# A change to a kernel

A Trainium2 kernel in raw Bass. Each change is traced through the code before it is run; then its result is given, and at the end why.

## The inputs

From the reference program:

~~~python
D_MODEL = 1024
BATCH = 1
SEQ = 256
DEPTH = 1
DEC_BATCH = 8
DEC_SEQ = 4
PAST_LEN = 2048
PAGE_SIZE = 128
N_META = 16
EPS = 1e-6
NEG_INF = -1e30
A_HEADS = 8
A_KV_HEADS = 2
A_HEAD_DIM = 64
A_GROUP = A_HEADS // A_KV_HEADS
WINDOW = 128
ATTN_BLOCK = 128
ROPE_THETA = 500000.0
ROPE_DIM = A_HEAD_DIM // 4
META_PAD = ATTN_BLOCK - N_META
B_HEADS = 4
B_KEY_DIM = 64
B_VAL_DIM = 128
GATE_RANK = 16
GATE_NORMALIZER = 16.0
GLA_CHUNK = 64
PEER_HEADS = 8
PEER_KEYS = 128
PEER_EXPERTS = PEER_KEYS * PEER_KEYS
PEER_QDIM = 128
PEER_HALF = PEER_QDIM // 2
PEER_TOPK = 16
PEER_BLOCK = 256
A_Q_WIDTH = A_HEADS * A_HEAD_DIM
A_KV_WIDTH = A_KV_HEADS * A_HEAD_DIM
B_QK_WIDTH = B_HEADS * B_KEY_DIM
B_V_WIDTH = B_HEADS * B_VAL_DIM
PROJ_SIZES = (A_Q_WIDTH, A_KV_WIDTH, A_KV_WIDTH, B_QK_WIDTH, B_QK_WIDTH, B_V_WIDTH, B_V_WIDTH, GATE_RANK, D_MODEL, D_MODEL)
PROJ_COLS = sum(PROJ_SIZES)
kernel_name = 'hybrid_swa_gla_peer_step'
_drawn_inputs = setup_inputs
def setup_inputs(seed: int = 0) -> dict:
    key = jax.random.key(seed)
    ks = jax.random.split(key, 21)
    def nrm(k, shape, scale):
        return jax.random.normal(k, shape, jnp.float32) * scale
    return {
        'x_prompt': nrm(ks[0], (BATCH, SEQ, D_MODEL), 1.0),
        'x_sample': nrm(ks[1], (DEC_BATCH, DEC_SEQ, D_MODEL), 1.0),
        'cache_k_window': nrm(ks[2], (DEPTH, DEC_BATCH, WINDOW, A_KV_HEADS, A_HEAD_DIM), 1.0),
        'cache_v_window': nrm(ks[3], (DEPTH, DEC_BATCH, WINDOW, A_KV_HEADS, A_HEAD_DIM), 1.0),
        'state_gla': nrm(ks[4], (DEPTH, DEC_BATCH, B_HEADS, B_KEY_DIM, B_VAL_DIM), 0.5),
        'meta_tokens': nrm(ks[5], (N_META, D_MODEL), 1.0),
        'g_norm_mix': 1.0 + nrm(ks[6], (DEPTH, D_MODEL), 0.05),
        'w_in': nrm(ks[7], (DEPTH, D_MODEL, PROJ_COLS), D_MODEL ** -0.5),
        'w_gate_up': nrm(ks[8], (DEPTH, GATE_RANK, B_QK_WIDTH), GATE_RANK ** -0.5),
        'b_gate': nrm(ks[9], (DEPTH, B_QK_WIDTH), 0.1),
        'attn_sinks': nrm(ks[10], (DEPTH, A_HEADS), 0.5),
        'g_gla_norm': 1.0 + nrm(ks[11], (DEPTH, B_VAL_DIM), 0.05),
        'w_branch_a': nrm(ks[12], (DEPTH, A_Q_WIDTH, D_MODEL), A_Q_WIDTH ** -0.5),
        'w_branch_b': nrm(ks[13], (DEPTH, B_V_WIDTH, D_MODEL), B_V_WIDTH ** -0.5),
        'w_out': nrm(ks[14], (DEPTH, D_MODEL, D_MODEL), D_MODEL ** -0.5),
        'g_norm_ffn': 1.0 + nrm(ks[15], (DEPTH, D_MODEL), 0.05),
        'w_peer_q': nrm(ks[16], (DEPTH, D_MODEL, PEER_HEADS * PEER_QDIM), D_MODEL ** -0.5),
        'peer_sub_keys': nrm(ks[17], (DEPTH, PEER_HEADS, 2, PEER_KEYS, PEER_HALF), PEER_HALF ** -0.5),
        'peer_u': nrm(ks[18], (DEPTH, PEER_EXPERTS, D_MODEL), D_MODEL ** -0.5),
        'peer_v': nrm(ks[19], (DEPTH, PEER_EXPERTS, D_MODEL), PEER_HEADS ** -0.5),
        'g_norm_final': 1.0 + nrm(ks[20], (D_MODEL,), 0.05),
    }
def setup_inputs(seed=0):
    import zlib
    import numpy as np
    out = dict(_drawn_inputs(seed))
    spreads = {}
    factors = {'attn_sinks': 8.0}
    for name, (base, spread) in spreads.items():
        noise = np.random.default_rng([zlib.crc32(name.encode()), seed]).standard_normal(out[name].shape)
        drawn = base * np.exp(spread * noise) if base else spread * noise
        out[name] = __import__('jax').numpy.asarray(drawn.astype(out[name].dtype))
    for name, factor in factors.items():
        out[name] = (out[name] * factor).astype(out[name].dtype)
    return out
~~~

## The kernel

This version passes the check below. Parts that the changes do not touch are left out, as marked.

~~~python
from contextlib import ExitStack
import numpy as np
import concourse.bass as bass
from concourse import mybir
F32 = mybir.dt.float32
F32R = mybir.dt.float32r
I32 = mybir.dt.int32
U32 = mybir.dt.uint32
ALU = mybir.AluOpType
ACT = mybir.ActivationFunctionType
AX_X = mybir.AxisListType.X
P = 128
D = 1024
KT = D // P
SEQ, META, DEC_B, DEC_T = 256, 16, 8, 4
SAMP = DEC_B * DEC_T
PAST, META_PAD, WINDOW = 2048, 112, 128
AH, AKV, AD = 8, 2, 64
AG = AH // AKV
ROPE = AD // 4
THETA = 500000.0
BH, BK, BV = 4, 64, 128
CHUNK = 64
RANK = 16
PH, PK, TOPK = 8, 128, 16
# ... lines 26 to 30 left out
A, B, C = 0, 1, 2
# ... lines 32 to 34 left out
NT = 304
NO = 288
AB = 256
# ... lines 38 to 49 left out
def shape_constants():
# ... lines 51 to 88 left out
    half = 8 * np.arange(8)[:, None] + np.arange(P)[None] // 16
    e8 = (q[:, :, None] % 64 == half).reshape(P, -1).astype(np.float32)
    return np.concatenate([c[k] for k in CST] + [e8], 1)
SECOND_GATES = (4, 5, 6, 7, 0, 1, 2, 3)
def psum_jobs():
    jobs = [("gvecT", "v")]
# ... lines 95 to 105 left out
    jobs += [(f"scB.{j}", "v") for j in range(AG)]
    jobs += [("spT0", "v"), ("spT1", "v"), ("ga2", "a"), ("spv0", "v"), ("spv1", "v"), ("soT0", "v"), ("soT1", "v"),
             ("ga3", "a")]
# ... lines 109 to 119 stand in the diff
DRAINS = {k: [n for n, e in JOBS if e == k] for k in "vax"}
ORDINAL = {n: i + 1 for e in "vax" for i, n in enumerate(DRAINS[e])}
# ... lines 122 to 130 left out
TILE_OF = (C, A, A, A, A, B, B, B, B)
NQ = N_UNITS * GROUPS
SUM_BANK = {C: 4, A: 6, B: 4}
# ... lines 134 to 145 left out
SHARED = [(8, 1)[q // GROUPS] if q < 2 * GROUPS else 2 for q in range(NQ)]
SPREADS = [q for q in range(NQ) if q % GROUPS % SHARED[q] == 0]
# ... lines 148 to 157 stand in the diff
    return n + 1 if n == 0 else n + 2
FINALS = [(C, (0,)), (A, (0, 1, 2, 3)), (B, (0, 1)), (B, (2, 3))]
FULL_AT = [GROUPS, 5 * GROUPS, NQ - 16, NQ]
def route_at(n):
    return 40 + 16 * (n - 2)
# ... lines 163 to 176 stand in the diff
for _n in range(2, N_UNITS):
    if _n > 2:
# ... lines 179 to 182 left out
WORK.sort(key=lambda w: w[2])
WORK_AT = {w[0]: i for i, w in enumerate(WORK)}
WORK_DRAINS = {e: [w[0] for w in WORK if w[1] == e] for e in "va"}
# ... lines 186 to 192 stand in the diff
PIECES = {w[0]: pieces_of(w[0], w[2]) for w in WORK}
def pieces_from(q):
# ... lines 195 to 197 left out
def hybrid_step(nc, x_prompt, x_sample, cache_k, cache_v, state_gla, meta_tokens, g_mix, w_in, w_gate_up, b_gate,
                sinks, g_gla, w_a, w_b, w_out, g_ffn, w_pq, sub_keys, peer_uv, g_final, cst_in,
                y_prompt, y_sample, nk_prompt, nv_prompt, ns_prompt, nk_sample, nv_sample, ns_sample):
    with ExitStack() as ctx:
        def row_bytes(shape):
            return -(-4 * int(np.prod(shape[1:])) // 32) * 32
        def place(at, *tensors):
            found = []
            for name, shape, *dt in tensors:
                found.append(nc.alloc_sbuf_tensor_at(name, shape, *(dt or [F32]), offset=at))
                at += row_bytes(shape)
            assert at <= SB_END, (tensors[-1], at)
            return found, at
        def sem(name):
            return ctx.enter_context(nc.semaphore(name))
        ps = ctx.enter_context(nc.psum_tensor("ps", [P, 8, 512], F32))
        (cst, x, hT, gvec, gT, stat, xqc, gq, gfq, cstat, fst, keys), at = place(
            SB_BASE, ("cst", [P, CST_COLS]), ("x", [P, 2, D]), ("hT", [P, KT, NT]), ("gvec", [19, P]), ("gT", [P, 19]),
            ("stat", [P, 4, 4]), ("xqc", [P, 256]), ("gq", [P, 256]), ("gfq", [P, 256]),
            ("cstat", [P, 4]), ("fst", [P, 3, 4, 4]), ("keys", [P, PH, P]))
        (junk,), _ = place(at - 4096, ("junk", [P, 4, 256]))
        e8raw = junk[:, :, :].rearrange("p a b -> p (a b)")
        yat_at = at
        (yaT, ybT, mT, ring), room_at = place(at, ("yaT", [P, AG, NO]), ("ybT", [P, BH, NO]), ("mT", [P, KT, AB]),
                                              ("ring", [P, RING, 4096]))
# ... lines 223 to 225 left out
        (hrow, xc), _ = place(l_end, ("hrow", [P, 3, D]), ("xc", [P, D]))
        (kcT, vc, kt, ket, qs, so, pss), h_at = place(
            g_at, ("kcT", [P, DEC_B, P]), ("vc", [P, DEC_B, P]), ("kt", [P, 2, NT]), ("ket", [P, 2, NT]),
            ("qs", [P, 2, P]), ("so", [P, 2, P]), ("pss", [P, 2, 160]))
        (qsz,), _ = place(g_at, ("qsz", [P, BH, DEC_B, SAMP]))
# ... lines 231 to 243 stand in the diff
                            ("st", 5120), ("vb", 6144), ("ke", 3072), ("vblk", 4096), ("eb", 2432), ("oss", 192),
                            ("mq", 2432), ("lrT", 1216), ("wgu", 1024)):
            marks[name] = at
            at += shape
        assert at == end, (at, end)
        (kc,), _ = place(marks["st"], ("kc", [P, DEC_B, P]))
# ... lines 250 to 263 stand in the diff
        (qp,), _ = place(marks["vb"] + 4096 + 2048, ("qp", [P, 2, P]))
        (e8, cand, pick, lists, idx, wT), at = place(
            at, ("e8", [P, 8, P], F32R), ("cand", [P, 2, TOPK * TOPK]), ("pick", [P, 2, TOPK, TOPK]),
            ("lists", [P, 4, 8, TOPK]), ("idx", [P, N_UNITS, GROUPS], I32), ("wT", [P, N_UNITS, GROUPS]))
        (wz_all, dots, acts, sv, si, sif, fv, fpos, fij, fijf, eij, rt, wsum), at = place(
            h_at + 16384, ("wz", [P, NS, 32]), ("dots", [P, NS]), ("acts", [P, 2, NS]), ("sv", [P, 2, 2, TOPK]),
            ("si", [P, 2, 2, TOPK], U32), ("sif", [P, 2, TOPK]), ("fv", [P, 2, TOPK]), ("fpos", [P, 2, TOPK], U32),
# ... lines 271 to 277 stand in the diff
        (uv2, uv3), _ = place(t_at[2], ("uv2", [P, 2 * D]), ("uv3", [P, 2 * D]))
        (hlb, uv4), _ = place(ring_at + 32768, ("hlb", [P, 2, D], F32R), ("uv4", [P, 2 * D]))
        (uv5, uv6), _ = place(t_at[0], ("uv5", [P, 2 * D]), ("uv6", [P, 2 * D]))
        (uv7,), _ = place(mt_at, ("uv7", [P, 2 * D]))
        (h2, hla), _ = place(t_at[1], ("h2", [P, 2, D]), ("hla", [P, 2, D], F32R))
        (gffn,), _ = place(yat_at, ("gffn", [P, D]))
# ... lines 284 to 290 left out
        def C_(name):
            at, w = CST_AT[name]
            return cst[:, at:at + w]
        ident = C_("ident")
# ... lines 295 to 300 left out
        quarters_landed, keys_landed, e8_landed, gffn_landed = (sem(k) for k in ("quarters_landed", "keys_landed",
                                                                                "e8_landed", "gffn_landed"))
        mixer_out = sem("mixer_out")
# ... lines 304 to 306 left out
        filled = sem("bank_filled")
        drained = {"v": sem("bank_drained_v"), "a": sem("bank_drained_a"), "x": sem("list_drained")}
        v_step = sem("v_step")
        a_step = sem("a_step")
        zeroed = sem("zeroed")
# ... lines 312 to 322 left out
        merged, c_merged, decayed = sem("merged"), sem("c_merged"), sem("decayed")
        x2_ready = sem("x2_ready")
# ... lines 325 to 331 stand in the diff
        work_drained = {"v": sem("work_drained_v"), "a": sem("work_drained_a")}
        spread, dotted, gelu_done, factored, wz_ready, combined = (sem(k) for k in (
            "spread", "dotted", "gelu_done", "factored", "wz_ready", "combined"))
        xq_ready, acc_read = sem("xq_ready"), sem("acc_read")
# ... lines 336 to 341 stand in the diff
            return ps[:, AT[job] % 8, :]
        def release(ins, job):
            ins.then_inc(drained[DRAINER[job]], 1)
        def need(eng, *names):
            for name in names:
                eng.wait_ge(drained[DRAINER[name]], ORDINAL[name])
# ... lines 348 to 352 left out
        def work_release(ins, job):
            ins.then_inc(work_drained[WORK[WORK_AT[job]][1]], 1)
        def work_need(eng, job):
            eng.wait_ge(work_drained[WORK[WORK_AT[job]][1]], WORK_ORDINAL[job])
# ... lines 357 to 361 left out
        def unit_dmas(unit):
# ... lines 363 to 374 left out
            at = dict(q=Q0, vb=VB0, gb=GB0, qkb=QB0, ga0=GA0, ga1=GA0 + 512, gr0=GR0, gr1=GR0 + 512)[unit]
            return [(full, w_in_v[:, :, at:at + 512])]
        landed_at, total = {}, [0] * 7
        for name, i, _ in UNITS:
# ... lines 379 to 384 left out
        def _(sp):
            for dst, src in ((gvec[0:8, :], g_mix[0].rearrange("(k p) -> k p", p=P)),
                             (gvec[8:16, :], g_ffn[0].rearrange("(k p) -> k p", p=P)),
                             (gvec[16:18, :], b_gate[0].rearrange("(k p) -> k p", p=P)), (gvec[18:19, :], g_gla)):
                sp.dma_start(dst, src).then_inc(gains_landed, 16)
            sp.dma_start(x[:, A, :], x_prompt[0, 0:128, :]).then_inc(x_in[A], 16)
            sp.dma_start(x[:, B, :], x_prompt[0, 128:256, :]).then_inc(x_in[B], 16)
            sp.dma_start(xc[0:SAMP, :], x_sample.rearrange("b t d -> (b t) d")).then_inc(x_in[C], 16)
            sp.dma_start(xc[SAMP:SAMP + META, :], meta_tokens).then_inc(x_in[C], 16)
# ... lines 394 to 401 stand in the diff
                    sp.wait_ge(mixer_out, 16 * 4)
                for dst, src in unit_dmas(unit):
                    sp.dma_start(dst, src).then_inc(unit_landed[i], 16)
                if unit == "ga0":
                    sp.wait_ge(roped, 3)
                    need(sp, "kv0", "kv1", "kv2")
                    for c0, prompt, sample in ((512, nk_prompt, nk_sample), (640, nv_prompt, nv_sample)):
                        sp.dma_start(prompt[0, 0].rearrange("s g d -> s (g d)"),
                                     qkv[:, B, c0:c0 + P]).then_inc(mixer_out, 16)
                        sp.dma_start(sample[0, :, WINDOW - DEC_T:WINDOW].rearrange("b t g d -> b t (g d)"),
                                     qkv[0:SAMP, C, c0:c0 + P]).then_inc(mixer_out, 16)
                if unit == "gb":
                    for c in range(4):
                        cols, lanes = slice(256 * c, 256 * c + 256), slice(32 * c, 32 * c + 32)
# ... lines 416 to 421 left out
                    sp.dma_start(keys[:, :, :].rearrange("n h (c d) -> n h c d", c=2),
                                 sub_keys[0].rearrange("h c n d -> n h c d")).then_inc(keys_landed, 16)
                if unit == "wq1":
                    sp.wait_ge(states_ready, 4 * 5)
                    for p in range(2):
                        sp.dma_start(ns_prompt[0, 0, 2 * p:2 * p + 2].rearrange("h d e -> (h d) e"),
                                     st[:, 4, p, :]).then_inc(mixer_out, 16)
                    need(sp, "us1.1")
                    for p in range(2):
                        sp.dma_start(ns_sample[0, :, 2 * p:2 * p + 2].rearrange("b h d e -> (h d) b e"),
                                     s0[:, p]).then_inc(mixer_out, 16)
                    sp.wait_ge(filled, AT["kk1"] + 1)
                    sp.dma_start(e8raw, cst_in[:, CST_COLS:CST_COLS + E8_COLS]).then_inc(e8_landed, 16)
            sp.dma_start(gffn[:, :], g_ffn[0:1, :].broadcast_to([P, D])).then_inc(gffn_landed, 16)
            for i, (t, parts) in enumerate(FINALS):
                sp.wait_ge(y_ready, i + 1)
                n, p0 = len(parts), parts[0]
                rows = y_sample.rearrange("b t d -> (b t) d") if t == C else y_prompt[0, 128 * t + 32 * p0:128 * t + 32 * (p0 + n)]
                for c in range(4):
                    cols, lanes = slice(256 * c, 256 * c + 256), slice(32 * c, 32 * c + 32)
                    sp.dma_start(rows[:, cols].rearrange("(q r) e -> r q e", q=n), xq[t][lanes, p0:p0 + n]
                                 ).then_inc(y_out[i], 16)
            sp.wait_ge(mixer_out, 16 * N_MIX_OUT)
            for i in range(len(FINALS)):
                sp.wait_ge(y_out[i], 16 * 4)
            sp.wait_ge(cache_copied, 16 * 2)
        @block.gpsimd
        def _(pool):
# ... lines 450 to 452 left out
            for dst, src in ((wgu[:, :], w_gate_up[0]),
                             (sinkb[:, :], sinks[0:1, :].broadcast_to([P, AH]))):
                pool.dma_start(dst, src).then_inc(small_landed, 16)
            for dst, src in ((kc[:, :, :], cache_k[0].rearrange("b s g d -> s b (g d)")),
# ... lines 457 to 459 left out
                pool.dma_start(dst, src).then_inc(cache_landed, 16)
# ... lines 461 to 464 left out
            for buf in (kz, qh, qs, qzs, pz, atm, ats):
                pool.memset(buf[:], 0.0).then_inc(zeroed, 1)
            pool.wait_ge(zeroed, 7)
            need(pool, "vb2")
            pool.wait_ge(cst_landed, 16)
            pool.wait_ge(filled, AT["spv1"] + 1)
            for m in range(BH):
# ... lines 472 to 478 stand in the diff
            pool.wait_ge(filled, AT["o1"] + 1)
            pool.memset(hlc[:, :].bitcast(F32), 0.0).then_inc(zeroed, 1)
            pool.wait_ge(c_normed, 1)
# ... lines 482 to 489 stand in the diff
                u, s = q // GROUPS, slot_of(q)
# ... lines 491 to 493 left out
                elif q == GROUPS + 16:
                    pool.wait_ge(listed, 3)
# ... lines 496 to 502 stand in the diff
                    pool.wait_ge(work_filled, WORK_AT["wB3"] + 1)
# ... lines 504 to 506 left out
                at = 16 * w + g
# ... lines 508 to 513 left out
        def _(pe):
            def open_(job):
                assert AT[job] == pe_at[0], (job, JOBS[pe_at[0]])
                pe_at[0] += 1
                if AT[job] >= 8:
                    need(pe, JOBS[AT[job] - 8][0])
                return ps[:, AT[job] % 8, :]
            pe_at = [0]
            def close(ins):
                ins.then_inc(filled, 1)
# ... lines 524 to 539 left out
            def turn_normed(t):
                pe.wait_ge(rows_normed, t + 1)
                r = ROWS[t]
                for half in range(2):
                    bank = open_(f"hT{t}.{half}").rearrange("p (k r) -> p k r", k=4)
                    for k in range(4):
                        c0 = (4 * half + k) * P
# ... lines 547 to 605 left out
            def second_gate(mt):
                unit_ready(pe, f"gr{mt // 4}")
                cols_of(f"gr{mt // 4}", f"gr{mt}", (mt % 4) * P, P, AB)
# ... lines 609 to 626 left out
            def branch(out, unit, mt, rows):
                w = slot(unit, 4)
                unit_ready(pe, unit)
                for j in range(4):
                    ins = pe.matmul(out, w[:, j, mt * P:mt * P + P], rows[:, j, 0:AB], start=(j == 0), stop=(j == 3))
                return ins
# ... lines 633 to 731 left out
            for h in range(BH):
                lanes = slice(SAMP * h, SAMP * h + SAMP)
                pe.matmul(bank[lanes, 0:BV], ats[:, h, :], vb[0:SAMP, C, h * BV:h * BV + BV], start=True, stop=False)
            for b in range(DEC_B):
                for h in range(BH):
                    lanes = slice(SAMP * h, SAMP * h + SAMP)
# ... lines 738 to 747 left out
            def sample_update(p):
                pe.wait_ge(decayed, 1)
                pe.wait_ge(vblk_ready, 2 * p + 2)
# ... lines 751 to 758 stand in the diff
                bank = open_(f"o{t}")
                need(pe, f"AT{t}")
# ... lines 761 to 769 left out
            def turn_read(t):
                bank = open_(f"ybT{t}").rearrange("p (j r) -> p j r", j=BH)
                need(pe, f"o{t}")
# ... lines 773 to 789 stand in the diff
            turn_read(A)
# ... lines 791 to 793 left out
            for m in range(2):
# ... lines 795 to 800 stand in the diff
            need(pe, "pqC")
# ... lines 802 to 823 stand in the diff
                for k in range(4):
# ... lines 825 to 833 left out
            def head_queries(bank, n):
                t, h0 = TILE_OF[n], 2 * ((n - 1) % 4)
# ... lines 836 to 841 left out
                for hh in range(2):
                    c0 = (h0 + hh) % 4 * P
# ... lines 844 to 847 left out
            def first_queries(bank, part):
# ... lines 849 to 852 left out
                for k in (2 * part, 2 * part + 1):
                    for hh in range(2):
                        ins = pe.matmul(bank[:, hh * P:hh * P + P], w[:, k, hh * P:hh * P + P],
                                        hT[:, k, COL[A]:COL[A] + P], start=(k == 0 and hh == 0), stop=True,
                                        skip_group_check=True)
# ... lines 858 to 871 stand in the diff
                q = SPREADS[k]
                t, g = TILE_OF[q // GROUPS], pick_of(q)[0]
                rows, v = (hlc[:, :], g % 4) if t == C else (hl[t][:, g // 8, :], g % 8)
# ... lines 875 to 889 left out
            def combine(q):
# ... lines 891 to 901 left out
                bank, c0 = SUM_BANK[t] + part // 2, part % 2 * 256
# ... lines 903 to 907 left out
            def out_quarter(out, t, i, part):
# ... lines 909 to 911 left out
                for k in range(4 * part, 4 * part + 4):
                    c0 = i % 2 * 256
# ... lines 914 to 916 left out
            def turn_rows(out, t, half):
                pe.wait_ge(rows_normed, 4 + t)
                bank = out.rearrange("p (k r) -> p k r", k=4)
                for k in range(4):
                    c0 = (4 * half + k) * P
                    ins = pe.transpose(bank[:, k, :], h2[:, t, c0:c0 + P], ident)
                return ins
            def turn_quarter(out, i):
                work_need(pe, f"wA{i}")
                for m in range(2):
                    c0 = 256 * i + m * P
# ... lines 928 to 978 left out
        def _(act):
            def drains(job):
                assert DRAINS["a"][a_at[0]] == job, (job, DRAINS["a"][a_at[0]])
                a_at[0] += 1
                return take(act, job)
            a_at, spare = [0], mT[:, 0:4, 0:256]
            def copy(out, in_, job):
                release(act.activation(out, in_, ACT.Copy), job)
# ... lines 987 to 990 left out
            def squares(t):
# ... lines 992 to 995 left out
                act.activation(spare[0:r], xrow[t][0:r, :].rearrange("p (a b) -> p a b", a=4), ACT.Square,
                               scale=D ** -0.5, accum_out=stat[0:r, t, 0:1]).then_inc(ssq_done, 1)
# ... lines 998 to 1043 left out
            def keep_gate(mt):
                copy(mT[:, mt, :], drains(f"ga{mt}")[:, 0:AB], f"ga{mt}")
            def quarter_gate(n, job):
                release(act.activation(sgq[:, n, :], drains(job)[:, 0:256], ACT.Sigmoid), job)
# ... lines 1048 to 1075 left out
            keep_gate(3)
            turn(B)
# ... lines 1078 to 1100 stand in the diff
                rms(oss[:, t, 2, :], oss[:, t, 0, :]).then_inc(o_root, 1)
            act.wait_ge(x2_ready, 1)
            act.activation(sgq[:, 0, :], xqc[:, :], ACT.Square, scale=D ** -0.5, accum_out=cstat[:, 0:1]
                           ).then_inc(c_ssq, 1)
            release(rms(cstat[:, 2:3], drains("sqC")[:, 0:1]), "sqC")
            def keep_second(mt):
                job = f"gr{mt}"
                release(act.activation(sgb[:, mt, :], drains(job)[:, 0:AB], ACT.Sigmoid), job)
            need(act, "ybT1")
            keep_second(SECOND_GATES[0])
# ... lines 1111 to 1117 stand in the diff
                for c in range(4):
                    ins = act.activation(hlc[64 * half:64 * half + 32, 256 * c:256 * c + 256],
                                         part[32 * c:32 * c + 32, :].bitcast(F32), ACT.Copy)
            ins.then_inc(h2_split, 1)
            def list_exp(n):
                act.wait_ge(fv_ready, lists_made(n))
                scale = stat[:, A, 3:4] if TILE_OF[n] == A else 1.0
                act.activation(rt[:, 2:4], rt[:, 2:4], ACT.Exp, scale=scale).then_inc(w_exp, 1)
# ... lines 1126 to 1130 left out
            def high_rows(t):
# ... lines 1132 to 1134 left out
                for half in range(2):
                    act.activation(hl[t][:, half, :], h2[:, t, :], ACT.Copy).then_inc(h2_high, 1)
# ... lines 1137 to 1140 left out
            def quarter_squares(i):
                work_need(act, f"wA{i}")
# ... lines 1143 to 1150 stand in the diff
            def weigh(q):
                u, s = q // GROUPS, q % NS
                g, w = pick_of(q)
                at = 16 * w + g
# ... lines 1155 to 1168 left out
                act.activation(wz[s], C_("slots")[:, 32 * (g % 4):32 * (g % 4) + 32], ACT.Copy,
                               scale=acts[:, 1, s:s + 1]).then_inc(wz_ready, 1)
            def keep_work(job):
# ... lines 1172 to 1176 left out
                if job[0] == "t":
                    for m in range(2):
                        k = 2 * n + m
                        ins = act.activation(hT[:, k, COL[A]:COL[A] + P], bank[:, m * P:m * P + P], ACT.Copy,
                                             scale=gT[:, 8 + k:9 + k])
# ... lines 1182 to 1242 left out
        def _(dve):
# ... lines 1244 to 1248 left out
            def drains(job):
                assert DRAINS["v"][v_at[0]] == job, (job, DRAINS["v"][v_at[0]])
                v_at[0] += 1
                return take(dve, job)
# ... lines 1253 to 1378 left out
            for b in range(DEC_B):
                c0 = (b % 4) * 32
# ... lines 1381 to 1403 left out
            for grp in range(2):
                job = f"spT{grp}"
                bank = drains(job)
                for b in range(4):
                    c0 = b * 32
# ... lines 1409 to 1414 left out
            for grp in range(2):
                job = f"soT{grp}"
                bank = drains(job)
                for g in range(AKV):
                    lanes = slice(g * AD, g * AD + AD)
                    c0 = 256 + grp * 16
                    out = yaT[lanes, :, c0:c0 + 16].rearrange("p j (b t) -> p j b t", t=DEC_T)
                    src = bank[lanes, 0:P].rearrange("p (b h t) -> p h b t", b=4, h=AH)[:, 4 * g:4 * g + 4]
# ... lines 1423 to 1425 left out
            for h in range(BH):
                src = qh[:, h, 256:288].unsqueeze(1).broadcast_to([P, DEC_B, SAMP])
                ins = dve.tensor_tensor(qsz[:, h], src, C_("batch").rearrange("p (b i) -> p b i", b=DEC_B), ALU.mult)
            ins.then_inc(qsz_ready, 1)
            for t in ORDER:
                job, r = f"AT{t}", OUTS[t]
                bank = drains(job)[0:r, 0:BH * r].rearrange("p (h i) -> p h i", h=BH)
# ... lines 1433 to 1435 left out
            last = [288 + META - 1, CHUNK - 1, 2 * CHUNK - 1, 3 * CHUNK - 1, 4 * CHUNK - 1]
            for n in range(5):
# ... lines 1438 to 1441 left out
                for p in range(2):
                    for hh in range(2):
                        lanes = slice(hh * BK, hh * BK + BK)
                        src = bank[lanes, p * 256 + hh * BV:p * 256 + hh * BV + BV]
# ... lines 1446 to 1456 left out
                dve.engine_nop().then_inc(states_ready, 1)
            job = "o2"
            bank = drains(job)
# ... lines 1460 to 1469 stand in the diff
            need(dve, "cga")
            job = "cza"
# ... lines 1472 to 1475 left out
            need(dve, "cgr")
# ... lines 1477 to 1482 stand in the diff
                    job = f"us{p}.{i}"
                    bank = drains(job).rearrange("p (b e) -> p b e", b=4)
                    part = s0[:, p, 4 * i:4 * i + 4, :]
                    release(dve.tensor_tensor(part, part, bank, ALU.add), job)
            def keep_read(t):
# ... lines 1488 to 1491 left out
                rows = yb[:, t, :].rearrange("r (h e) -> r h e", h=BH)
                release(dve.tensor_tensor(rows, bank.rearrange("r (h e) -> r h e", h=BH),
                                          oss[:, t, 3, :].unsqueeze(2).broadcast_to([P, BH, BV]), ALU.mult), job)
            def gate_read(t):
# ... lines 1496 to 1507 stand in the diff
            dve.wait_ge(quarters_landed, 16 * 12)
            release(dve.tensor_tensor(xqc[:, :], xqc[:, :], bank[:, 0:256], ALU.add), job)
            need(dve, job)
            dve.engine_nop().then_inc(x2_ready, 1)
            need(dve, "sqC")
# ... lines 1513 to 1532 stand in the diff
                if side == "a":
                    return dve.tensor_tensor(mT[:, m, :], bank[:, 0:AB], mT[:, m, :], ALU.mult)
                return dve.tensor_tensor(sgb[:, m, :], bank[:, 0:AB], sgb[:, m, :], ALU.mult)
            def merge_end(m):
                dve.tensor_tensor(mT[:, m, :], mT[:, m, :], sgb[:, m, :], ALU.add).then_inc(merged, 1)
# ... lines 1538 to 1652 left out
            def take_list(n, bank):
# ... lines 1654 to 1659 stand in the diff
            release(ins, "list0")
# ... lines 1661 to 1672 stand in the diff
                return dve.tensor_copy(wT[:, 1, cols], bank[:, 16:32])
            def dot(q):
# ... lines 1675 to 1677 left out
                half = half_of(SPREAD_OF[q])
                rows = ps[:, half:half + 2, :]
                u = uv[slot_of(q)][:, 0:D].rearrange("p (a b) -> p a b", a=2)
                dve.tensor_tensor_reduce(u, rows, u, 1.0, 0.0, ALU.mult, ALU.add, dots[:, s:s + 1]).then_inc(dotted, 1)
            def drain_work(job, q):
# ... lines 1683 to 1688 left out
                elif job[0] == "w":
# ... lines 1690 to 1692 left out
                    if n == 3:
                        work_need(dve, job)
                        dve.engine_nop().then_inc(x2_ready, 1)
                elif job[0] == "l":
# ... lines 1697 to 1701 left out
                    dve.engine_nop().then_inc(weights_listed, 1)
# ... lines 1703 to 1791 left out
~~~

## The check

Each version is built for the chip and then run in the instruction-level simulator with its race detector on. The run must end, and the outputs must be finite and agree with the reference within bounds. A version can fail by a data race, a semaphore race, a deadlock, NaN or inf, wrong values, a read of memory that it has not written, or a refusal by the build. The simulator fills memory that was never written with NaN and refuses most reads of bytes that still belong to an earlier tile. The race detector takes semaphore waits and drains, with what follows from them, as order. Queue order serves between TensorE's matmuls and transposes, except in the row-tile case below; on another engine it does not order a compute instruction's write after an earlier compute instruction's read, whatever the distance. It also counts as data races, when nothing orders them, two engines on one PSUM bank and 32-partition quadrant, reads included; two matmuls from different row tiles of one tiling mode into one bank and quadrant; and two Pool instructions in which different Q7 cores both read or both write the same 16 partitions, the cores being counted from each operand's start partition. A wait on an engine's compute instruction covers its earlier compute instructions. Most reads of SBUF or PSUM bytes last written under another tensor's name are refused, padding included.

## Change 1, to the kernel above

~~~diff
--- before.py
+++ after.py
@@ -109,11 +109,11 @@
     jobs += [(f"pTB.{i}", "a") for i in range(4)] + [("ga4", "a"), ("pvB", "a")]
     jobs += [(f"keT{t}", "a") for t in ORDER] + [(f"AT{t}", "v") for t in ORDER] + [("ga5", "a")]
     jobs += [(f"up{n}", "v") for n in range(5)] + [("ga6", "a"), ("ga7", "a"), ("o2", "v"), ("cgr", "a"), ("ybT2", "v")]
-    jobs += [("cza", "v"), ("czb", "v"), ("us0.0", "v"), ("us0.1", "v"), ("o0", "v"), ("mTq", "v"), ("us1.0", "v"),
-             ("us1.1", "v"), ("o1", "v"), ("woC", "v"), ("sqC", "a"), ("ybT0", "v"), ("ybT1", "v"), ("hTC", "v"), ("gr4", "a"), ("pqC", "a"), ("pqTC", "a"),
-             ("kk0", "v"), ("kk1", "v"), ("gr5", "a"), ("psC", "a")]
-    jobs += [(f"gr{m}", "a") for m in SECOND_GATES[2:7]] + [("list0", "x"), (f"gr{SECOND_GATES[7]}", "a"),
-                                                           ("za0", "v"), ("zb0", "v")]
+    jobs += [("cza", "v"), ("czb", "v"), ("o0", "v"), ("mTq", "a"), ("o1", "v"), ("woC", "v"), ("us0.0", "v"),
+             ("us0.1", "v"), ("sqC", "a"), ("ybT0", "v"), ("ybT1", "v"), ("hTC", "v"), (f"gr{SECOND_GATES[0]}", "a"),
+             ("us1.0", "v"), ("us1.1", "v"), ("kk0", "v"), ("kk1", "v"), ("pqC", "a"), ("pqTC", "a"), ("psC", "a")]
+    jobs += [(f"gr{m}", "a") for m in SECOND_GATES[1:6]] + [("list0", "x")]
+    jobs += [(f"gr{m}", "a") for m in SECOND_GATES[6:8]]
     return jobs
 JOBS = psum_jobs()
 AT = {name: i for i, (name, _) in enumerate(JOBS)}
@@ -148,10 +148,10 @@
 SPREAD_OF = [sum(p <= q for p in SPREADS) - 1 for q in range(NQ)]
 HALF_ROUTE = (((0, 1, 2, 3), (4, 5, 6, 7), (8, 9, 10, 11), (12,)),
               ((0, 1), (2, 3), (4, 5, 6), (7, 8, 9), (10, 11), (12,)))
-ROUTE_FROM = (19, 31)
+ROUTE_FROM = (20, 31)
 FIRST_ROUTE = {ROUTE_FROM[w] + i: (w, steps) for w in range(2) for i, steps in enumerate(HALF_ROUTE[w])}
-QUARTER_AT = (13, 15, 16, 17)
-NORM_AT, HIGH_AT, LOW_AT = (23, 56), (24, 66), (26, 74)
+QUARTER_AT = (14, 16, 17, 18)
+NORM_AT, HIGH_AT, LOW_AT = (24, 56), (25, 66), (27, 74)
 def half_of(k):
     return 0 if SPREADS[k] < GROUPS else 2 * ((k + 1) % 2)
 def lists_made(n):
@@ -163,14 +163,14 @@
 def steps_at(n, q):
     return (q - route_at(n),) if 0 <= q - route_at(n) < 14 else ()
 WORK = []
-MERGES = [f"z{_s}{_m}" for _s in "ab" for _m in range(1, KT)]
-MERGE_AT = (-1, -1, 0, 1, 2, 3, 3, 4, 5, 6, 7, 7, 8, 9)
+MERGES = [f"z{_s}{_m}" for _s in "ab" for _m in range(KT)]
+MERGE_AT = (-1, -1, 0, 1, 2, 3, 3, 4, 5, 6, 7, 7, 8, 9, 10, 11)
 for _i, _z in enumerate(MERGES):
     WORK += [(_z, "v", MERGE_AT[_i], MERGE_AT[_i] + (1 if _z == "zb7" else 2), (5, 6, 7, 2)[_i % 4])]
-WORK += [("wA0", "v", 11, 12, 5), ("wA1", "v", 13, 14, 6), ("wA2", "v", 14, 15, 7), ("wA3", "v", 16, 16, 5),
-         ("tA0", "a", 13, 14, 2), ("tA1", "a", 15, 16, 2), ("tA2", "a", 15, 16, 6), ("tA3", "a", 16, 16, 2),
-         ("pq1", "a", 17, 17, 3), ("ps1", "a", 17, 17, 7), ("la1", "v", 22, 22, 2), ("lb1", "v", 36, 36, 5)]
-for _i, (_q, _b) in enumerate(((19, 5), (21, 7), (24, 6), (26, 5))):
+WORK += [("wA0", "v", 12, 13, 5), ("wA1", "v", 14, 15, 6), ("wA2", "v", 15, 16, 7), ("wA3", "v", 17, 17, 5),
+         ("tA0", "a", 14, 15, 2), ("tA1", "a", 16, 17, 2), ("tA2", "a", 16, 17, 6), ("tA3", "a", 17, 17, 2),
+         ("pq1", "a", 18, 18, 3), ("ps1", "a", 18, 18, 7), ("la1", "v", 23, 23, 2), ("lb1", "v", 36, 36, 5)]
+for _i, (_q, _b) in enumerate(((20, 5), (22, 7), (25, 6), (27, 5))):
     WORK += [(f"wB{_i}", "v", _q, _q + (1 if _i == 1 else 2), _b)]
 WORK += [("hB0", "a", 57, 57, 5), ("hB1", "a", 58, 58, 4), ("pq2", "a", 33, 34, 5), ("ps2", "a", 37, 38, 5),
          ("fq0", "a", 36, 37, 4)]
@@ -186,7 +186,7 @@
 WORK_ORDINAL = {n: i + 1 for e in "va" for i, n in enumerate(WORK_DRAINS[e])}
 def pieces_of(job, last):
     if job == "pq1":
-        return 14, 16, 17, 17
+        return 15, 17, 18, 18
     if job in ("wA0", "wA2"):
         return last, last
     return (last - 1, last) if job[0] == "w" else (last,)
@@ -231,13 +231,12 @@
         (qzs, pz, pnT, qh, atm), at = place(
             h_at, ("qzs", [P, DEC_B, P]), ("pz", [P, 2, 4 * P]), ("pnT", [SAMP, 2, P]), ("qh", [P, BH, NT]),
             ("atm", [P, 2, BH, P]))
-        (osq,), _ = place(h_at, ("osq", [P, 2 * BH, BV]))
         (ropet,), _ = place(h_at - 1280, ("ropet", [P, 10, 2 * ROPE]))
         (ats, kTs, sinkb, sinkr, sinkt, soft, softs, gate, yb, ybq, s0, st, vb, ke, vblk, eb, oss, _, lrT, wgu), end = place(
             at, ("ats", [SAMP, BH, SAMP]), ("kTs", [P, SAMP]), ("sinkb", [P, AH]), ("sinkr", [P, 1]),
             ("sinkt", [P, AH]), ("soft", [P, 6, AH]), ("softs", [P, 6, 2]), ("gate", [P, BH, NO]), ("yb", [P, 2, 512]),
             ("ybq", [P, BV]), ("s0", [P, 2, DEC_B, BV]), ("st", [P, 5, 2, BV]), ("vb", [P, 3, 512]),
-            ("ke", [P, 3, 2, P]), ("vblk", [SAMP, DEC_B, BV]), ("eb", [P, 2, NT]), ("oss", [P, 3, 4, BH]),
+            ("ke", [P, 3, 2, P]), ("vblk", [P, DEC_B, BV]), ("eb", [P, 2, NT]), ("oss", [P, 3, 4, BH]),
             ("spent", [P, 2, NT]), ("lrT", [RANK, NT]), ("wgu", [RANK, 256]))
         marks = {}
         for name, shape in (("ats", 512), ("small", 128 + 32 * 3 + 192 + 64), ("gate", 4608), ("yb", 4608), ("s0", 8192),
@@ -250,14 +249,15 @@
         (bcum,), _ = place(marks["mq"], ("bcum", [P, 2, NT]))
         (mq, mTc), _ = place(marks["mq"], ("mq", [P, 256]), ("mTc", [P, KT, SAMP]))
         (sgq,), _ = place(marks["lrT"], ("sgq", [P, 2, 256]))
-        (vblk1,), _ = place(h_at + 4096, ("vblk1", [SAMP, DEC_B, BV]))
-        vblks = (vblk, vblk1)
+        vblks = (vblk[0:SAMP], vblk[64:64 + SAMP])
         vbT = sm[:, 0:5, :].rearrange("p h k -> p (h k)")[:, 0:BH * NT].rearrange("p (h n) -> p h n", h=BH)
         xrow = (x[:, 0, :], x[:, 1, :], xc[:, :])
         t_at = [room_at, l_end, g_at, h_at]
         (sgb,), _ = place(marks["gate"], ("sgb", [P, KT, AB]))
-        (kbd, sc), at = place(marks["s0"], ("kbd", [P, PH, 2 * PK]), ("sc", [P, 2, 2, 2 * PK]))
-        assert at <= marks["vb"]
+        (sc,), at = place(marks["s0"], ("sc", [P, 2, 2, 2 * PK]))
+        assert at <= marks["st"]
+        (keysT,), at = place(marks["st"], ("keysT", [P, PH, PK]))
+        assert at <= marks["st"] + 4096
         (hlc, hiq, loq, qpc, pqc), at = place(
             marks["vb"], ("hlc", [P, D], F32R), ("hiq", [P, 256], F32R), ("loq", [P, 256], F32R),
             ("qpc", [P, 2, P]), ("pqc", [P, 256]))
@@ -271,7 +271,8 @@
             ("fij", [P, 2, TOPK], U32), ("fijf", [P, 2, TOPK]), ("eij", [P, 2, TOPK]), ("rt", [P, 4, TOPK]),
             ("wsum", [P, 2, 2]))
         assert at <= marks["gate"], (at, marks["gate"])
-        (htc, h2q), _ = place(marks["eb"] - 1024, ("htc", [P, KT, SAMP]), ("h2q", [P, 256]))
+        (htc,), _ = place(marks["mq"], ("htc", [P, KT, SAMP]))
+        (h2q,), _ = place(marks["eb"], ("h2q", [P, 256]))
         tslots = [nc.alloc_sbuf_tensor_at(f"tslot{i}", [P, 4096], F32, offset=t) for i, t in enumerate(t_at)]
         wz = [wz_all[:, s, :] for s in range(NS)]
         (uv0, uv1), _ = place(ring_at + 16384, ("uv0", [P, 2 * D]), ("uv1", [P, 2 * D]))
@@ -325,7 +326,7 @@
         c_ssq, c_normed, c_high, c_low = (sem(k) for k in ("c_ssq", "c_normed", "c_high", "c_low"))
         h2_high, h2_split = sem("h2_high"), sem("h2_split")
         e8_ready = sem("e8_ready")
-        kbd_ready = sem("kbd_ready")
+        keys_turned = sem("keys_turned")
         fv_ready, w_exp, routed = sem("fv_ready"), sem("w_exp"), sem("routed")
         listed, weights_listed = sem("listed"), sem("weights_listed")
         work_filled = sem("work_filled")
@@ -336,6 +337,7 @@
         pool_turn = sem("pool_turn")
         fin_ssq, y_ready = sem("fin_ssq"), sem("y_ready")
         quarter_ssq, scale_ready = sem("quarter_ssq"), sem("scale_ready")
+        half_scored = sem("half_scored")
         N_SMALL_IN, N_CACHE_IN, N_MIX_OUT = 2, 4, 8
         def take(eng, job):
             eng.wait_ge(filled, AT[job] + 1)
@@ -394,8 +396,6 @@
             for unit, i, last in UNITS:
                 if last in WORK_AT:
                     sp.wait_ge(work_filled, WORK_AT[last] + 1)
-                elif last == "o1":
-                    need(sp, "o1")
                 elif last:
                     sp.wait_ge(filled, AT[last] + 1)
                 if unit == "wa":
@@ -472,7 +472,7 @@
                 if m == 2:
                     pool.wait_ge(filled, AT["us0.1"] + 1)
                 src = vb[0:SAMP, C, m * BV:m * BV + BV].unsqueeze(1).broadcast_to([SAMP, DEC_B, BV])
-                pool.tensor_tensor(vblks[m % 2][:, :, :], src,
+                pool.tensor_tensor(vblks[m % 2], src,
                                    C_("batch_rows")[0:SAMP].unsqueeze(2).broadcast_to([SAMP, DEC_B, BV]), ALU.mult
                                    ).then_inc(vblk_ready, 1)
             pool.wait_ge(vblk_ready, BH)
@@ -482,8 +482,6 @@
             pool.tensor_copy(hiq[:, :], h2q[:, :]).then_inc(c_high, 1)
             pool.wait_ge(c_high, 1)
             pool.tensor_tensor(loq[:, :], h2q[:, :], hiq[:, :].bitcast(F32), ALU.subtract).then_inc(c_low, 1)
-            pool.wait_ge(mixer_out, 16 * N_MIX_OUT)
-            pool.memset(kbd[:, :, :], 0.0).then_inc(zeroed, 1)
             pool.wait_ge(e8_landed, 16)
             pool.tensor_copy(e8[:, :, :].rearrange("p v m -> p (v m)"), e8raw).then_inc(e8_ready, 1)
             def gather(q):
@@ -496,7 +494,7 @@
                 elif q % GROUPS == 0:
                     pool.wait_ge(listed, lists_made(u))
                 if q == 0:
-                    pool.wait_ge(filled, AT["gr2"] + 1)
+                    pool.wait_ge(filled, AT["woC"] + 1)
                 if q == 2:
                     pool.wait_ge(filled, AT["gr3"] + 1)
                 if q == WIDER:
@@ -751,8 +749,8 @@
                 for i in range(2):
                     bank = open_(f"us{p}.{i}")
                     for hh in range(2):
-                        lanes = slice(BK * hh, BK * hh + BK)
-                        ins = pe.matmul(bank[lanes, :], ke[0:SAMP, C, p, lanes], vblks[hh][:, 4 * i:4 * i + 4, :],
+                        lanes, rows = slice(BK * hh, BK * hh + BK), slice(64 * hh, 64 * hh + SAMP)
+                        ins = pe.matmul(bank[lanes, :], ke[rows, C, p, lanes], vblks[hh][:, 4 * i:4 * i + 4, :],
                                         start=True, stop=True)
                     close(ins)
             def read_states(t):
@@ -773,17 +771,16 @@
                 for h in range(BH):
                     ins = pe.transpose(bank[:, h, :], yb[:, t, h * BV:h * BV + BV], ident)
                 close(ins)
-            sample_update(0)
             read_states(A)
             bank = open_("mTq")
             pe.wait_ge(c_merged, 1)
             for m in range(2):
                 ins = pe.transpose(bank[:, m * P:m * P + P], mq[:, m * P:m * P + P], ident)
             close(ins)
-            sample_update(1)
             read_states(B)
             need(pe, "mTq")
             quarters_of("wo", "woC", mTc)
+            sample_update(0)
             bank = open_("sqC")
             pe.wait_ge(c_ssq, 1)
             close(pe.matmul(bank[:, 0:1], C_("quad"), cstat[:, 0:1], start=True, stop=True))
@@ -795,6 +792,13 @@
                 ins = pe.transpose(bank[:, m * P:m * P + P], h2q[:, m * P:m * P + P], ident)
             close(ins)
             second_gate(SECOND_GATES[0])
+            sample_update(1)
+            pe.wait_ge(keys_landed, 16)
+            for i in range(2):
+                bank = open_(f"kk{i}").rearrange("p (h n) -> p h n", h=4)
+                for h in range(4):
+                    ins = pe.transpose(bank[:, h, :], keys[:, 4 * i + h, :], ident)
+                close(ins)
             need(pe, "hTC")
             quarters_of("wq", "pqC", htc)
             bank = open_("pqTC")
@@ -802,22 +806,22 @@
             for b in range(2):
                 ins = pe.transpose(bank[:, b * P:b * P + P], pqc[:, b * P:b * P + P], ident)
             close(ins)
-            pe.wait_ge(keys_landed, 16)
-            for i in range(2):
-                bank = open_(f"kk{i}").rearrange("p (h n) -> p h n", h=4)
-                for h in range(4):
-                    ins = pe.transpose(bank[:, h, :], keys[:, 4 * i + h, :], ident)
-                close(ins)
-            second_gate(SECOND_GATES[1])
             bank = open_("psC")
             need(pe, "pqTC")
-            pe.wait_ge(kbd_ready, 1)
-            for b in range(2):
-                for c in range(4):
-                    ins = pe.matmul(bank[32 * c:32 * c + 32, 256 * b:256 * b + 256], qpc[:, b, 32 * c:32 * c + 32],
-                                    kbd[:, 2 * c + b, :], start=True, stop=True)
+            pe.wait_ge(keys_turned, 1)
+            for half in range(2):
+                lanes = slice(64 * half, 64 * half + 64)
+                if half:
+                    pe.wait_ge(half_scored, 1)
+                for b in range(2):
+                    c0 = 256 * b + PK * half
+                    for c in range(4):
+                        ins = pe.matmul(bank[32 * c:32 * c + 32, c0:c0 + PK], qpc[lanes, b, 32 * c:32 * c + 32],
+                                        keysT[lanes, 2 * c + b, :], start=True, stop=True)
+                if half == 0:
+                    ins.then_inc(half_scored, 1)
             close(ins)
-            for mt in SECOND_GATES[2:7]:
+            for mt in SECOND_GATES[1:6]:
                 second_gate(mt)
             def spread_lists(bank, n):
                 pe.wait_ge(routed, lists_made(n))
@@ -858,14 +862,20 @@
                 return ins
             def head_scores(bank, n):
                 h0 = 2 * ((n - 1) % 4)
-                for hh in range(2):
-                    ins = pe.matmul(bank[:, hh * 256:hh * 256 + 256], qp[:, hh, :], kbd[:, h0 + hh, :],
-                                    start=True, stop=True)
+                for half in range(2):
+                    lanes = slice(64 * half, 64 * half + 64)
+                    if half:
+                        pe.wait_ge(half_scored, n + 1)
+                    for hh in range(2):
+                        k0 = 256 * hh + PK * half
+                        ins = pe.matmul(bank[:, k0:k0 + PK], qp[lanes, hh, :], keysT[lanes, h0 + hh, :],
+                                        start=True, stop=True)
+                    if half == 0:
+                        ins.then_inc(half_scored, 1)
                 return ins
             close(spread_lists(open_("list0"), 0))
-            second_gate(SECOND_GATES[7])
-            close(branch(open_("za0")[:, 0:AB], "wa", 0, yaT))
-            close(branch(open_("zb0")[:, 0:AB], "wb", 0, ybT))
+            for mt in SECOND_GATES[6:8]:
+                second_gate(mt)
             need(pe, *(DRAINS[e][-1] for e in "vax"))
             pe.wait_ge(e8_ready, 1)
             def spread_rows(k):
@@ -1078,23 +1088,27 @@
             for t in ORDER:
                 job, r = f"keT{t}", ROWS[t]
                 bank = drains(job).rearrange("p (c d) -> p c d", c=4)
+                if t == C:
+                    act.activation(ke[64:64 + SAMP, C], bank[0:SAMP, 0:2, :], ACT.Copy)
                 copy(ke[0:r, t], bank[0:r, 0:2, :], job)
             for mt in range(5, KT):
                 keep_gate(mt)
             load_sqrt()
             bank = take(act, "o2")
-            act.activation(osq[:, 0, :], bank[:, 0:BV], ACT.Square, scale=BV ** -0.5,
+            act.activation(ybq[:, :], bank[:, 0:BV], ACT.Square, scale=BV ** -0.5,
                            accum_out=oss[:, C, 0, 0:1]).then_inc(o_squared, 1)
             act.wait_ge(o_squared, 1)
             rms(oss[:, C, 2, 0:1], oss[:, C, 0, 0:1]).then_inc(o_root, 1)
             quarter_gate(1, "cgr")
             need(act, "ga7")
             act.activation(mT[:, :, :], mT[:, :, :], ACT.Sigmoid).then_inc(first_gate_ready, 1)
+            bank = drains("mTq")[:, 0:256].rearrange("p (m c r) -> p c m r", m=2, c=4)
+            copy(mTc[:, :, :].rearrange("p (c m) r -> p c m r", m=2), bank, "mTq")
             for t in (A, B):
                 bank = take(act, f"o{t}")
                 act.wait_ge(o_squared, t + 1)
                 for h in range(BH):
-                    ins = act.activation(osq[:, BH * t + h, :], bank[:, h * BV:h * BV + BV], ACT.Square,
+                    ins = act.activation(sgq[:, h // 2, h % 2 * BV:h % 2 * BV + BV], bank[:, h * BV:h * BV + BV], ACT.Square,
                                          scale=BV ** -0.5, accum_out=oss[:, t, 0, h:h + 1])
                 ins.then_inc(o_squared, 1)
                 act.wait_ge(o_squared, t + 2)
@@ -1111,7 +1125,7 @@
             need(act, "us1.1")
             copy(pqc[:, :], drains("pqC")[:, 0:256], "pqC")
             copy(qpc[:, :, :].rearrange("p b r -> p (b r)"), drains("pqTC")[:, 0:256], "pqTC")
-            keep_second(SECOND_GATES[1])
+            act.wait_ge(mixer_out, 16 * N_MIX_OUT)
             copy(sc[:, 0].rearrange("r h n -> r (h n)"), drains("psC"), "psC")
             act.wait_ge(c_low, 1)
             for half, part in enumerate((hiq, loq)):
@@ -1143,8 +1157,8 @@
                 cols = slice(256 * i, 256 * i + 256)
                 act.activation(h2[:, A, cols], x[:, A, cols], ACT.Square, scale=D ** -0.5,
                                accum_out=fst[:, A, 1, i:i + 1]).then_inc(quarter_ssq, 1)
-            keep_second(SECOND_GATES[2])
-            keep_second(SECOND_GATES[3])
+            for mt in SECOND_GATES[1:4]:
+                keep_second(mt)
             list_exp(0)
             for mt in SECOND_GATES[4:]:
                 keep_second(mt)
@@ -1460,10 +1474,6 @@
             dve.wait_ge(o_root, 1)
             link(dve.reciprocal(oss[:, C, 3, 0:1], oss[:, C, 2, 0:1]))
             release(dve.tensor_scalar(ybq[:, :], bank[:, 0:BV], oss[:, C, 3, 0:1], None, ALU.mult), job)
-            for p in range(2):
-                decay = eb[:, p, 256:288].rearrange("p (b t) -> p b t", t=DEC_T)[:, :, DEC_T - 1:DEC_T]
-                ins = dve.tensor_tensor(s0[:, p], s0[:, p], decay.broadcast_to([P, DEC_B, BV]), ALU.mult)
-            ins.then_inc(decayed, 1)
             job = "ybT2"
             bank = drains(job)[:, 0:P].rearrange("p (j r) -> p j r", j=BH)
             release(dve.tensor_tensor(ybT[:, :, 256:NO], bank, gate[:, :, 256:NO], ALU.mult), job)
@@ -1477,6 +1487,10 @@
             release(dve.tensor_tensor(sgq[:, 1, :], bank[:, 0:256], sgq[:, 1, :], ALU.mult), job)
             need(dve, job)
             dve.tensor_tensor(mq[:, :], mq[:, :], sgq[:, 1, :], ALU.add).then_inc(c_merged, 1)
+            for p in range(2):
+                decay = eb[:, p, 256:288].rearrange("p (b t) -> p b t", t=DEC_T)[:, :, DEC_T - 1:DEC_T]
+                ins = dve.tensor_tensor(s0[:, p], s0[:, p], decay.broadcast_to([P, DEC_B, BV]), ALU.mult)
+            ins.then_inc(decayed, 1)
             dve.wait_ge(decayed, 1)
             def sample_state(p):
                 for i in range(2):
@@ -1496,12 +1510,7 @@
                 job, cols = f"ybT{t}", slice(COL[t], COL[t] + P)
                 bank = drains(job).rearrange("p (j r) -> p j r", j=BH)
                 release(dve.tensor_tensor(ybT[:, :, cols], bank, gate[:, :, cols], ALU.mult), job)
-            sample_state(0)
             keep_read(A)
-            job = "mTq"
-            bank = drains(job)[:, 0:256].rearrange("p (m c r) -> p c m r", m=2, c=4)
-            release(dve.tensor_copy(mTc[:, :, :].rearrange("p (c m) r -> p c m r", m=2), bank), job)
-            sample_state(1)
             keep_read(B)
             job = "woC"
             bank = drains(job)
@@ -1513,20 +1522,19 @@
             link(dve.reciprocal(cstat[:, 3:4], cstat[:, 2:3]))
             dve.scalar_tensor_tensor(out=h2q[:, :], in0=xqc[:, :], scalar=cstat[:, 3:4], in1=gq[:, :], op0=ALU.mult,
                                      op1=ALU.mult).then_inc(c_normed, 1)
+            sample_state(0)
             gate_read(A)
             gate_read(B)
             job = "hTC"
             bank = drains(job)[:, 0:256].rearrange("p (m c r) -> p c m r", m=2, c=4)
             release(dve.tensor_copy(htc[:, :, :].rearrange("p (c m) r -> p c m r", m=2), bank), job)
-            dve.wait_ge(zeroed, 9)
+            sample_state(1)
             for i in range(2):
                 job = f"kk{i}"
                 bank = drains(job).rearrange("p (h n) -> p h n", h=4)
-                dve.tensor_copy(kbd[0:64, 4 * i:4 * i + 4, 0:PK], bank[0:64])
-                ins = dve.tensor_copy(kbd[64:P, 4 * i:4 * i + 4, PK:2 * PK], bank[64:P])
-                release(ins, job)
+                release(dve.tensor_copy(keysT[:, 4 * i:4 * i + 4, :], bank), job)
             need(dve, "kk1")
-            dve.engine_nop().then_inc(kbd_ready, 1)
+            dve.engine_nop().then_inc(keys_turned, 1)
             def merge(bank, side, m):
                 if side == "b":
                     need(dve, f"gr{m}")
@@ -1654,6 +1662,7 @@
                 dve.tensor_copy(idx[:, n, :], bank[:, 0:32]).then_inc(listed, 1)
                 return dve.tensor_copy(wT[:, n, :], bank[:, 32:64])
             need(dve, "psC")
+            dve.wait_ge(c_low, 1)
             for step in range(14):
                 route_step(0, step)
             ins = take_list(0, drains_list())
@@ -1661,12 +1670,6 @@
             need(dve, "list0")
             dve.engine_nop().then_inc(weights_listed, 1)
             dve.wait_ge(first_gate_ready, 1)
-            for m in range(1):
-                for side in "ab":
-                    job = f"z{side}{m}"
-                    release(merge(drains(job), side, m), job)
-                need(dve, job)
-                merge_end(m)
             def take_half(w, bank):
                 cols = slice(16 * w, 16 * w + 16)
                 dve.tensor_copy(idx[:, 1, cols], bank[:, 0:16]).then_inc(listed, 1)
~~~

### Trace

1. The hunks in order.
- JOBS tail reordered: `mTq` goes to ACT, `za0`/`zb0` leave.
- ROUTE_FROM, QUARTER_AT, NORM/HIGH/LOW shift by one; MERGES has 16 entries; most WORK times and the `pq1` pieces shift by one.
- `osq` and `vblk1` go; `vblk` becomes [P,..], with halves at rows 0 and 64.
- `kbd` goes; `sc` is at s0, `keysT` at st, `htc` at mq. `kbd_ready` becomes `keys_turned`; `half_scored` is new.
- SP: `need(sp,"o1")` becomes a filled wait.
- Pool: new `vblks` output, no kbd memset or mixer_out wait, gather 0 waits for `woC`.
- PE: `us` row tiles, new order, split scores.
- ACT: second `ke` copy, squares into `ybq`/`sgq`, `mTq` copy, mixer_out wait.
- DVE: later decay, new order, `c_low` wait, `za0`/`zb0` block removed.

2. Does each engine follow the job order? With cza=0: czb1 o0=2 mTq3 o1=4 woC5 us0=6,7 sqC8 ybT0=9 ybT1=10 hTC11 gr4=12 us1=13,14 kk=15,16 pqC17 pqTC18 psC19 gr5,6,7,0,1=20..24 list0=25 gr2,gr3=26,27. The printed PE calls follow this. ACT goes cgr, mTq, sqC, gr4, pqC, pqTC, psC, gr5,6,7, then 0,1,2,3, which is its list. DVE goes cza, czb, o0, o1, woC, us0, ybT0, ybT1, hTC, us1, kk0, kk1, also its list. The asserts hold where visible.

3. Is there a cycle through bank reuse? Each `open_` needs the job eight back: o0 needs up4, us0.0 needs cgr, gr4 needs o1, us1.0 needs woC, kk1 needs sqC, psC needs hTC, list0 needs pqC, gr3 needs psC. None of those drains waits on a later job. ACT takes mTq before squaring o0. PE fills mTq after `c_merged`, which DVE signals before `keep_read(A)`. Pool waits for us0.1 before m=2, and PE us0 needs only `vblk_ready` 2. SP stops at us1.1 and kk1 under wq1. Both lie after gr4 now, but kk1 lay after gr4 before as well, so the set of units needed by that point has not grown. ACT's `mixer_out` 128 is met by 4+2+2 DMAs of 16.

4. Squares into `ybq` and `sgq`. For C, ACT writes `ybq` and waits `o_squared` 1, and DVE writes it after `o_root` 1. For A and B, does `sgq` collide with DVE's gate products? ACT has waited for mTq filled, hence for `c_merged`, whose instruction follows both products and the `need(dve, job)` wait. A to B is separated by `o_squared` 2, and B to the sqC square by the wait at 3. The sgq race therefore does not arise.

5. SP's weaker o1 wait. The o1 drain wait would have protected the `osq` scratch at h_at and `vblk1`. Both are gone. What remains there and is read by o1 (`qh`, `atm`) is covered by filled.

6. `vblk` and `ke`. SAMP is 32. Pool writes vblk[0:32] and [64:96] from inputs both starting at partition 0. `m == 2` waits for us0.1, which also covers m=3. PE waits for 2 and then 4. ACT writes ke[64:96, C] from bank rows 0:32 before the releasing copy on rows 0:48, so the keTC release covers it. The matmul takes ke[64:96] with vblk[64:96], K=32 at row 64. Can the two row tiles collide in a bank? Output lanes are 0:64 and 64:128, different quadrants, and the check counts matmuls from different row tiles of one tiling mode only when they go into one bank and quadrant.

7. Space and overlays in bytes. s0 has 8192; `sc` takes 2·2·256·4=4096. `keysT` takes 8·128·4=4096 of st's 5120, and st[:,4], read by the ns_prompt DMA, starts at 4096, so it is untouched. PE's st reads ended with o1, before kk0. `sc` is written only after every mixer DMA. `htc` is 1024 at mq, `mTc` lies at mq+1024; PE read mq in mTq, before hTC is filled. `h2q` stays at eb and its 1024 bytes end where decay column 256 begins.

8. Lists overlay. From ke+2048: e8 4096, so cand begins at ke+6144, and its second 1024 bytes start at eb, which is `h2q`. Pool reads `h2q` for `loq`; can DVE's cand write overtake it? The new `dve.wait_ge(c_low, 1)` closes that. `pick` and `lists` reach into mq and `htc`, read by PE for pqC before psC, and DVE has `need(dve, "psC")`. `idx`/`wT` lie over `sgq`, last written by ACT before psC. Pool's e8 copy follows `e8_landed`, whose DMA follows the us1.1 drain; Pool's own `vblk` writes were awaited by `wait_ge(vblk_ready, BH)`.

9. The removed zeroed 9 and mixer_out waits. The hlc memset precedes `c_low` on Pool, and ACT fills hlc after `c_low`. DVE writes `keysT` whole, so no zero fill is needed.

10. Split scores. Rows 64c+d of `keysT` are half c of each head. psC half 0 uses rows 0:64 into columns 256b..+128; half 1 uses rows 64:128 into 256b+128..+128, the same bank and quadrants. Different row tiles there would collide, but PE waits for `half_scored` 1, set by the last matmul of half 0. For n=1 the count reaches 2 and the wait is n+1=2; the last n=8 gives 9. `start=True` clears bits, not data, per the Trainium skill's PSUM page, and nothing accumulates. The columns equal those of the block-diagonal product.

11. WORK. MERGE_AT has 16 entries: za0,za1=-1, za2=0 … za7=4, zb0=5 … zb7=11. Banks repeat every four: i=0 drains at 1 and i=4 fills at 2; i=3 drains at 3, i=7 fills at 4; i=11 drains at 9, i=15 fills at 11. zb7 drains at 12 (bank 2), tA0 fills at 14. zb4 (bank 5) drains at 10, wA0 fills at 12. The gap from zb7's drain to wA0 shrank from one slot to none. Can PE at 12 wait on a DVE that waits on PE? zb7 was filled at 11, and the old wA3→tA3 pair has the same shape within slot 16, needing a DVE drain between two PE fills of one slot, so a same-slot handoff is already workable. The loop itself is left out.

12. Gather 0 waits for woC rather than gr2. `listed` already implies list0 and so gr1 filled. Before, gr3 came after list0 and gather 0 did not wait for it, so gather 0's slot cannot hold the unit that gr0..gr3 read; gathers from q=2 still wait for gr3. UNITS and WIDER are left out.

13. Weighing. No fault was followed to a failure. The riskiest new access is the second row tile's write into psC's bank and quadrants, closed by `pe.wait_ge(half_scored, 1)`; next is cand over `h2q`, closed by the `c_low` wait. Residual risk sits in the hidden unit table and pipeline loop. The version is expected to pass.

Verdict before the run: it passes the check (chance of passing: 77 in 100).

### Result

The version passed the check. It also gave the right result on a Trainium2 chip.

## Why change 1 passed

A near version failed with a data race:

~~~text
RaceCondition: Single-core race (core 0)
WRITE(cand_122) without proper synchronization with prior op READ(h2q_141) which is Pool instruction #29, but this WRITE is only synchronized with Pool instructions through #26.
Prior Instruction I-294 :  PL TensorTensor wait:S[c_high]>=1 out=[dt.float32r@loq_117_set:[[256, 128], [1, 256]]] in=[dt.float32@h2q_141_set:[[256, 128], [1, 256]], dt.float32@hiq_116_set:[[256, 128], [1, 256]]] op=AluOpType.subtract  update:S[c_low]++1
[cut]
~~~

From that version to this one:

~~~diff
--- before.py
+++ after.py
@@ -1663,4 +1663,5 @@
                 return dve.tensor_copy(wT[:, n, :], bank[:, 32:64])
             need(dve, "psC")
+            dve.wait_ge(c_low, 1)
             for step in range(14):
                 route_step(0, step)
~~~

The place most easily broken is the second half of `cand`. `e8` starts at ke+2048, so `cand` starts at ke+6144. `eb` is at ke+7168, so `cand`'s second 1024 bytes are `h2q`.

Pool reads `h2q` in the subtraction that makes `loq`. In the old kernel DVE ran `dve.wait_ge(zeroed, 9)` before the `kk` copies. The ninth increment was the `kbd` memset, placed after the `loq` subtraction on Pool, so that wait covered the read. The change removes both memset and wait.

`need(dve, "psC")` does not replace them, because ACT releases psC before its own `act.wait_ge(c_low, 1)`. The only remaining order is the added `dve.wait_ge(c_low, 1)` before `route_step(0, step)`.

The near version lacks only that line. Its message names the pair: WRITE(cand_122) against READ(h2q_141), Pool #29, I-294, which updates `c_low`. DVE was ordered only through #26, likely the last `vblks` write, reached through `vblk_ready` and the `us1` matmuls. The deciding rule is the check's: semaphore waits make order, and a wait on an engine's compute instruction covers its earlier compute instructions. On the chip, the Trainium skill's overview calls unsynced concurrent access to one memory a real hazard. This version also gave the right result there.

The trace in hindsight. The forecast was right. Step 8 decided it: it placed `cand` at ke+6144, its second 1024 bytes at `eb` over `h2q`, and named the `c_low` wait as what closes it. Step 13 ranked that second, behind `half_scored`, which also holds. Step 1 is loose, since only the first entries of `ROUTE_FROM`, `NORM_AT`, `HIGH_AT` and `LOW_AT` shift by one. Step 9 listed the removed `zeroed` 9 wait only as zero fill; its cover of the `h2q` read was left to step 8. Steps 11 and 12 rested partly on the left-out pipeline loop, UNITS and WIDER; the pass settles the doubts about a slot-12 handoff and about gather 0 for the simulator, and the right result on the chip agrees with it.

To carry over. When a change removes a memset and the wait on it, list every earlier instruction of that engine which the wait also covered, and check each buffer those instructions read against later writes to the same bytes under another name.
